# A change to a kernel

A Trainium2 kernel in raw Bass. Each change is traced through the code before it is run; then its result is given, and at the end why.

## The inputs

From the reference program:

~~~python
D_MODEL = 1024
BATCH = 1
SEQ = 256
DEPTH = 1
DEC_BATCH = 8
DEC_SEQ = 1
PAST_LEN = 2048
PAGE_SIZE = 128
D_CONV = D_MODEL
CONV_W = 3
N_RET_HEADS = 4
RET_DK = D_MODEL // N_RET_HEADS
RET_DV = 2 * RET_DK
RET_QK = N_RET_HEADS * RET_DK
RET_VDIM = N_RET_HEADS * RET_DV
RET_CHUNK = 128
ROPE_BASE = 10000.0
N_EXPERTS = 32
TOP_K = 4
D_FF = D_MODEL
SWIGLU_ALPHA = 1.702
SWIGLU_LIMIT = 7.0
EXPERT_BLOCK = 128
NORM_EPS = 1e-5
SPLIT_WIDTHS = (D_CONV, D_CONV, D_CONV, RET_QK, RET_QK, RET_VDIM, RET_VDIM, D_MODEL, D_MODEL)
N_IN_COLS = sum(SPLIT_WIDTHS)
kernel_name = "hybrid_conv_retention_moe_step"
_drawn_inputs = setup_inputs
def setup_inputs(seed: int = 0) -> dict:
    key = jax.random.key(seed)
    ks = jax.random.split(key, 20)
    f32 = jnp.float32
    nrm = lambda k, s, sc: jax.random.normal(k, s, f32) * sc
    return {
        "x_prompt": nrm(ks[0], (BATCH, SEQ, D_MODEL), 1.0),
        "x_sample": nrm(ks[1], (DEC_BATCH, DEC_SEQ, D_MODEL), 1.0),
        "state_conv": nrm(ks[2], (DEPTH, DEC_BATCH, CONV_W - 1, D_CONV), 0.5),
        "state_ret": nrm(ks[3], (DEPTH, DEC_BATCH, N_RET_HEADS, RET_DK, RET_DV), 0.1),
        "norm1": 1.0 + nrm(ks[4], (DEPTH, D_MODEL), 0.02),
        "w_in": nrm(ks[5], (DEPTH, D_MODEL, N_IN_COLS), D_MODEL ** -0.5),
        "conv_w": nrm(ks[6], (DEPTH, CONV_W, D_CONV), CONV_W ** -0.5),
        "w_a": nrm(ks[7], (DEPTH, D_CONV, D_MODEL), D_CONV ** -0.5),
        "w_b": nrm(ks[8], (DEPTH, RET_VDIM, D_MODEL), RET_VDIM ** -0.5),
        "w_o": nrm(ks[9], (DEPTH, D_MODEL, D_MODEL), D_MODEL ** -0.5),
        "norm2": 1.0 + nrm(ks[10], (DEPTH, D_MODEL), 0.02),
        "w_router": nrm(ks[11], (DEPTH, D_MODEL, N_EXPERTS), D_MODEL ** -0.5),
        "b_router": nrm(ks[12], (DEPTH, N_EXPERTS), 0.01),
        "w_e1": nrm(ks[13], (DEPTH, N_EXPERTS, D_MODEL, 2 * D_FF), D_MODEL ** -0.5),
        "b_e1": nrm(ks[14], (DEPTH, N_EXPERTS, 2 * D_FF), 0.02),
        "w_e2": nrm(ks[15], (DEPTH, N_EXPERTS, D_FF, D_MODEL), D_FF ** -0.5),
        "b_e2": nrm(ks[16], (DEPTH, N_EXPERTS, D_MODEL), 0.02),
        "norm_f": 1.0 + nrm(ks[17], (D_MODEL,), 0.02),
    }
def setup_inputs(seed=0):
    import zlib
    import numpy as np
    out = dict(_drawn_inputs(seed))
    spreads = {}
    factors = {'b_router': 2.813, 'b_e1': 5.501, 'b_e2': 6.277, 'norm_f': 2.87}
    for name, (base, spread) in spreads.items():
        noise = np.random.default_rng([zlib.crc32(name.encode()), seed]).standard_normal(out[name].shape)
        drawn = base * np.exp(spread * noise) if base else spread * noise
        out[name] = __import__('jax').numpy.asarray(drawn.astype(out[name].dtype))
    for name, factor in factors.items():
        out[name] = (out[name] * factor).astype(out[name].dtype)
    return out
~~~

## The kernel

This version passes the check below. Parts that the changes do not touch are left out, as marked.

~~~python
import concourse.bass as bass
from concourse import mybir
from contextlib import ExitStack
import numpy as np
F32 = mybir.dt.float32
BF16 = mybir.dt.bfloat16
I32 = mybir.dt.int32
ALU = mybir.AluOpType
ACT = mybir.ActivationFunctionType
AX = mybir.AxisListType
D = 1024
LP = 256
NS = 8
T = LP + NS
TT = 3
ROWS = (128, 128, NS)
KD = D // 128
H = 4
DK = D // H
DV = 2 * DK
NV = DV // 128
PAST = 2048
E = 32
TOP = 4
SLOTS = 64
PAIRS = E // 2
MAX_ROUNDS = -(-T // SLOTS)
ALPHA = 1.702
LIMIT = 7.0
EPS = 1e-5
PRIMED = 1
# ... lines 32 to 37 stand in the diff
SPLITS = ((0, 2, 0, D), (0, 0, 0, D), (1, 2, 0, D), (1, 0, 0, D),
          (0, 1, 0, D // 2), (0, 1, D // 2, D), (1, 1, 0, D // 2), (1, 1, D // 2, D))
# ... lines 40 to 50 left out
WIDE_SLOTS = RING_SLOTS + 2
# ... lines 52 to 54 left out
C_ID = 0
C_TRI = C_ID + 128
C_KDEC = C_TRI + 128
C_SLOT = C_KDEC + 2 * H
C_THR = C_SLOT + SLOTS
C_PICK = C_THR + MAX_ROUNDS
C_COS = C_PICK + E + 2
C_SIN, C_COSK, C_SINK = C_COS + T, C_COS + 2 * T, C_COS + 3 * T
C_MASK = C_COS + 4 * T
N_CONST = C_MASK + H * LP
# ... lines 65 to 112 left out
        for half in range(2):
# ... lines 114 to 120 left out
def filling_alone(r, half, n, last):
    late = slot_of(half, n) >= WIDE_SLOTS // 2
# ... lines 123 to 142 left out
def laid_out_tail(inputs):
    p = np.arange(128)
    same_row = (p[:, None] % 32 == p[None, :] % 32).astype(np.float32)
# ... lines 146 to 152 stand in the diff
def mixer_order():
    main = []
    def proj(name, work=3.6):
        main.extend([(("proj", name, j), work) for j in range(4)])
    for h in range(H):
# ... lines 158 to 168 stand in the diff
        if turned:
            main.insert(len(main) - 2, turned.pop())
# ... lines 171 to 174 left out
    now, last, n = 0.0, 0.0, 0
    values_at = {}
    for event, work in main:
# ... lines 178 to 195 left out
        if n < H * NS and n // NS in values_at and now - values_at[n // NS] > VALUES_TO_STEP \
# ... lines 197 to 200 left out
            last = now
# ... lines 202 to 204 left out
    for name in ("wa", "gb", "wb"):
        for g in range(2):
            order += [("proj", (name, g), j) for j in range(4)]
    at = {e: i for i, e in enumerate(order)}
# ... lines 209 to 215 stand in the diff
    def use(name, bank):
        count[bank] += 1
        plan[name] = (bank, count[bank])
# ... lines 219 to 241 left out
    for n, (t, g) in enumerate([(0, 0), (0, 1), (1, 0), (1, 1)]):
        use(("hT", t, g), 5 + n % 3)
    use("logits", 1)
# ... lines 245 to 253 stand in the diff
    plan, uses = bank_plan(order)
    ctx = ExitStack()
    with ctx:
        def sb(name, shape, dt=F32):
            return ctx.enter_context(nc.sbuf_tensor(name, shape, dt))
        def sem(name):
            return ctx.enter_context(nc.semaphore(name))
        ring = sb("ring", [128, RING, CH])
        hx = sb("hx", [128, TT, D])
        cst = sb("cst", [128, N_CONST])
# ... lines 264 to 266 left out
        router = sb("router", [128, KD, E])
# ... lines 268 to 272 left out
        arena = sb("arena", [128, 21700])
        def view(at, *dims):
            n = int(np.prod(dims))
            assert at + n <= 21700
            v = arena[:, at:at + n]
            if len(dims) == 2:
                v = v.rearrange("p (a b) -> p a b", a=dims[0])
            if len(dims) == 3:
                v = v.rearrange("p (a b c) -> p a b c", a=dims[0], b=dims[1])
            return v
# ... lines 283 to 289 left out
        sg = view(6592, 2, 4, T)
        qT = view(8704, 4, T)
# ... lines 292 to 307 stand in the diff
        cc = view(8704, 4, T)
        U = view(9760, 4, T + 2)
# ... lines 310 to 314 left out
        gbs = view(8704, KD, T)
        xn2 = [view(0, D), cst[:, C_COS:C_COS + D], view(1024, D)]
# ... lines 317 to 327 stand in the diff
        pick = view(2240, SLOTS).bitcast(BF16).rearrange("p (e s) -> p e s", e=2)
        xgT = view(0, KD, 128)
        gcl = view(1024, 2, 512)
        ucl = view(15072, 2, 512)
        sig = view(16096, 2, 512)
# ... lines 333 to 335 left out
        actT = view(17120, 2, 512)
        ysb = view(18144, D)
        pgT = view(21344, LP + 32)
# ... lines 339 to 355 left out
        psum = [ctx.enter_context(nc.psum_tensor(f"bank{n}", [128, 512], F32)) for n in range(8)]
        cos, sin = cst[:, C_COS:C_COS + T], cst[:, C_SIN:C_SIN + T]
        cosk, sink = cst[:, C_COSK:C_COSK + T], cst[:, C_SINK:C_SINK + T]
        ident = cst[:, C_ID:C_ID + 128]
# ... lines 360 to 363 left out
        v_kept_dram = nc.dram_tensor("v_kept", (len(DEFERRED), 128, 2, DV), F32, kind="Internal").ap()
        k_kept_dram = nc.dram_tensor("k_kept", (len(DEFERRED), 128, 2, DK), F32, kind="Internal").ap()
# ... lines 366 to 382 left out
        qk_ready = sem("qk_ready")
        vs_out = [sem("vs_out0"), sem("vs_out1")]
        gate_sig, st_out = sem("gate_sig"), sem("st_out")
# ... lines 386 to 388 left out
        vb_in = [sem(f"vb_in{n}") for n in range(2)]
        S_scaled, S_new, S_read = sem("S_scaled"), sem("S_new"), sem("S_read")
# ... lines 391 to 397 stand in the diff
        sumsq2, mean2, root2 = sem("sumsq2"), sem("mean2"), sem("root2")
        part_ready, rest_ready, parts_zero = sem("part_ready"), sem("rest_ready"), sem("parts_zero")
        h_decode, xps_ready = sem("h_decode"), sem("xps_ready")
        xn2_ready, below_max, gate_exp = sem("xn2_ready"), sem("below_max"), sem("gate_exp")
        selected, routed, rounds_ready = sem("selected"), sem("routed"), sem("rounds_ready")
# ... lines 403 to 405 left out
        pg_turned, pgT_ready = sem("pg_turned"), sem("pgT_ready")
        up_done, g_clip, u_clip, sig_ready, ug_ready, act_ready = (sem("up_done"), sem("g_clip"), sem("u_clip"),
                                                                   sem("sig_ready"), sem("ug_ready"), sem("act_ready"))
        act_turned, actT_ready, down_done = sem("act_turned"), sem("actT_ready"), sem("down_done")
        y_ready, y_hi_ready = sem("y_ready"), sem("y_hi_ready")
        combined, added, round_done = sem("combined"), sem("added"), sem("round_done")
        hs_zero, hs_ready, tail_in, pad_zero = sem("hs_zero"), sem("hs_ready"), sem("tail_in"), sem("pad_zero")
# ... lines 413 to 417 left out
        def fill(pe, name):
            bank, n = plan[name]
            if n > 1:
                pe.wait_ge(emptied[bank], n - 1)
            return psum[bank]
        def fills(ins, name):
            ins.then_inc(filled[plan[name][0]], 1)
        def read(eng, name):
            bank, n = plan[name]
            eng.wait_ge(filled[bank], n)
            return psum[bank]
        def empties(ins, name):
            ins.then_inc(emptied[plan[name][0]], 1)
        def was_read(eng, name):
            bank, n = plan[name]
            eng.wait_ge(emptied[bank], n)
        def was_filled(eng, name):
            bank, n = plan[name]
            eng.wait_ge(filled[bank], n)
# ... lines 437 to 440 left out
        def _(sp):
# ... lines 442 to 487 left out
            def load_pair(it, pair, half, first=False, alone=False, last=False):
# ... lines 489 to 502 left out
                for n in FIRST_ORDER if first else range(PAIR_CHUNKS):
                    at = slot_of(half, n)
# ... lines 505 to 527 left out
            sp.wait_ge(rounds_ready, 1)
            rounds = sp.value_load(rounds_i[0:1, 0:1], min_val=1, max_val=MAX_ROUNDS)
            with sp.If(rounds > 1):
                with sp.Fori(1, rounds) as r:
                    load_pair(r * PAIRS, 0, 0, alone=True)
                    load_rest(r)
# ... lines 534 to 541 stand in the diff
                sp.dma_start(o["y_sample"][:, 0, 256 * j:256 * (j + 1)], hs[32 * j:32 * j + NS, :]).then_inc(y_out, 16)
            sp.wait_ge(y_scaled, 1)
            sp.dma_start(o["y_prompt"][0, 0:128, :], hx[:, 0, :]).then_inc(y_out, 16)
            sp.wait_ge(y_scaled, 2)
            sp.dma_start(o["y_prompt"][0, 128:256, 0:512], hx[:, 1, 0:512]).then_inc(y_out, 16)
            sp.wait_ge(y_out, 16 * 7)
            sp.wait_ge(kept_out, 16 * len(DEFERRED))
        @block.gpsimd
        def _(pool):
            pool.memset(stat[:, :], 1.0).then_inc(const_set, 1)
            pool.memset(ones[:, :], 1.0).then_inc(const_set, 1)
# ... lines 553 to 593 left out
            pool.wait_ge(rT_ready, H)
            was_filled(pool, ("ss", H - 1))
            pool.memset(pgT[:, T:LP + 32], 0.0).then_inc(pad_zero, 1)
            pool.dma_start(b1[0:E, :], a["b_e1"][0]).then_inc(late_in, 16)
            pool.dma_start(b2[0:E, :], a["b_e2"][0]).then_inc(late_in, 16)
# ... lines 599 to 607 stand in the diff
            pool.memset(xps[:, :], 0.0).then_inc(parts_zero, 1)
            def rest(i):
# ... lines 610 to 615 left out
                else:
                    src, dst = xn2[t][0:n, lo:hi], xp[:, t, 2, lo:hi] if t < 2 else sample_part[0:n, 2, :]
                    pool.wait_ge(rest_ready, SPLITS.index((0, t, lo, hi)) + 1)
# ... lines 619 to 624 stand in the diff
            pool.wait_ge(rounds_ready, 1)
            rounds = pool.value_load(rounds_i[0:1, 0:1], min_val=1, max_val=MAX_ROUNDS)
            pool.wait_ge(routed, 1)
            with pool.Fori(0, rounds) as r:
                with pool.Fori(0, PAIRS) as pair:
                    it = r * PAIRS + pair
                    e = 2 * pair + 2
                    pool.wait_ge(P_ready, 2 * it + (2 + PRIMED))
                    pool.tensor_copy(rgc[:, :, :, :], rg[:, :, :, bass.ds(e, 2)]).then_inc(cols_ready, 1)
                    pool.wait_ge(pick_read, it + (1 + PRIMED))
                    pool.tensor_copy(pick[:, :, :],
                                     cst[:, bass.ds(e + C_PICK, 2)].rearrange("p (e o) -> p e o", o=1)
                                     .to_broadcast([128, 2, SLOTS])).then_inc(pick_ready, 1)
                pool.wait_ge(cols_ready, PAIRS * (r + 1))
# ... lines 639 to 646 left out
        def _(ac):
# ... lines 648 to 657 left out
            for event in order:
                what, *which = event
                if what == "prep":
                    n = which[0]
                    ac.wait_ge(S_in[n % 3], 16 * (n // 3 + 1))
                    ac.activation(S[n % 3], S[n % 3], ACT.Copy, scale=gamma(n // NS)).then_inc(S_scaled, 1)
                    continue
                if what == "dot":
# ... lines 666 to 668 left out
                    if n >= 2:
                        was_h, was_b = divmod(n - 2, NS)
                        if was_b == NS - 1:
# ... lines 672 to 689 stand in the diff
                            ac.wait_ge(vs_out[(h - 1) % 2], 64 * ((h - 1) // 2 + 1))
                        empties(ac.activation(vs_sb[:, :], bank[:, 0:128], ACT.Copy), event)
                elif what == "vs":
# ... lines 693 to 695 left out
                elif what == "kt":
                    bank = read(ac, event)
                    if h == H - 1:
                        ac.wait_ge(saved, 32)
                    for t in range(2):
                        ins = ac.activation(ktok[:, t, :], bank[:, DK * t:DK * (t + 1)], ACT.Copy,
                                            scale=cst[:, C_KDEC + 2 * h + t:C_KDEC + 2 * h + t + 1])
                    empties(ins, event)
                elif what == "out":
                    for g in range(2):
                        use = ("out", h, g)
                        bank = read(ac, use)
                        empties(ac.activation(rT[:, NV * h + 2 * g:NV * h + 2 * g + 2, 0:LP],
                                              bank[:, :].rearrange("p (a q) -> p a q", a=2), ACT.Copy), use)
# ... lines 710 to 725 stand in the diff
                    ac.dma_start(o["ret_prompt"][0, 0, h].rearrange("(k p) v -> p k v", p=128), st[:, :, :]).then_inc(st_out, 16)
                elif what == "sqr":
                    was_read(ac, ("rsT", h))
# ... lines 729 to 733 left out
                elif what == "ss":
# ... lines 735 to 737 left out
                    empties(ac.activation(rinv[:, :], bank[:, 0:T], ACT.Sqrt, scale=1.0 / DV, bias=stat[:, 15:16]), event)
                elif what == "ct":
# ... lines 740 to 746 stand in the diff
                            was_read(ac, ("ct", g))
                        ac.dma_start(o["conv_prompt"][0, 0], ctok[0:2, :]).then_inc(ctok_out, 16)
                        ac.dma_start(o["conv_sample"][0, :, 1, :], ctok[2:2 + NS, :]).then_inc(ctok_out, 16)
                elif what == "proj":
                    (name, g), j = which
                    if name == "g":
# ... lines 753 to 755 left out
                        ac.activation(sg[:, g % 2, j, :], bank[:, 0:T], ACT.Sigmoid).then_inc(gate_sig, 1)
# ... lines 757 to 782 left out
            use = ("wo", 2, 0)
# ... lines 784 to 799 left out
            ac.wait_ge(rest_ready, SPLITS.index((1, 2, 0, D)) + 1)
            ac.wait_ge(part_ready, SPLITS.index((1, 2, 0, D)) + 1)
            for part in range(3):
                ac.activation(xps[32 * part:32 * part + NS, :], sample_part[0:NS, part, :], ACT.Copy).then_inc(xps_ready, 1)
            ac.wait_ge(hs_zero, 1)
            for j in range(4):
                ac.activation(hs[32 * j:32 * j + NS, :], hx[0:NS, 2, 256 * j:256 * (j + 1)], ACT.Copy).then_inc(hs_ready, 1)
            for c in range(2):
                was_read(ac, ("wo", 1, c))
            ac.wait_ge(xps_ready, 3)
# ... lines 810 to 812 left out
            def low_half(g):
                ac.wait_ge(gathered, 2 * g + (1 + PRIMED))
# ... lines 815 to 850 stand in the diff
            for n, (t, c) in enumerate(ADD_TILES):
                ac.wait_ge(added, ADDS * PAIRS * rounds + (n + 2))
# ... lines 853 to 862 left out
                if n == 1:
                    ac.wait_ge(hs_summed, 1)
                    ac.activation(stat[:, 7:8], psum[3][:, 0:1], ACT.Sqrt, scale=1.0 / D, bias=stat[:, 15:16]).then_inc(hs_root, 1)
            ac.wait_ge(inv3, 2)
            ac.wait_ge(gained, 1)
            ac.activation(y_gained, y_gained, ACT.Copy, scale=stat[:, 11:12]).then_inc(y_last, 1)
# ... lines 869 to 875 stand in the diff
            for primed in (P_ready, xg_hi):
                v.sem_inc(primed, PRIMED)
            v.sem_inc(added, ADDS)
            def own(ins):
                steps[0] += 1
                ins.then_inc(dve, 1)
# ... lines 882 to 930 left out
            def rotate(event):
# ... lines 932 to 947 left out
                v.wait_ge(qk_ready, qk[0])
            qk = [0]
            for event in order:
                what, *which = event
                if what == "prep":
# ... lines 953 to 958 left out
                    v.scalar_tensor_tensor(S[n % 3][:, 1, :], vb[n % 2], ks[:, h % 2, NS + b:NS + b + 1],
                                           S[n % 3][:, 1, :], ALU.mult, ALU.add).then_inc(S_new, 1)
                elif what == "dot":
# ... lines 962 to 968 stand in the diff
                elif what == "step" and which[0] % NS == NS - 1:
                    h = which[0] // NS
                    empties(v.tensor_copy(rs_t[:, :], read(v, ("rs", h))[:, 0:128]), ("rs", h))
# ... lines 972 to 982 left out
                elif what == "ss":
# ... lines 984 to 991 left out
                        ins = v.tensor_tensor(rT[:, NV * h + j, :], rT[:, NV * h + j, :], sg[:, h % 2, j, :], ALU.mult)
# ... lines 993 to 1002 stand in the diff
                    settle()
                elif what == "sc":
# ... lines 1005 to 1008 left out
                    own(v.tensor_tensor(sc[:, 0:LP], bank[:, 0:LP], mask(h, LP), ALU.mult))
# ... lines 1010 to 1016 stand in the diff
                        was_read(v, ("proj", ("ch", g), j))
# ... lines 1018 to 1030 left out
                elif what == "proj":
                    (name, g), j = which
# ... lines 1033 to 1039 stand in the diff
                            normalize()
                        if (name, g, j) == ("q", 0, 3):
# ... lines 1042 to 1050 left out
                    elif name == "ch":
                        bank = read(v, event)
# ... lines 1053 to 1058 stand in the diff
                        empties(v.tensor_tensor(U[:, j, 2:T + 2], bank[:, 0:T], cc[:, j, :], ALU.mult), event)
                    elif name == "cb":
# ... lines 1061 to 1076 left out
            def turned(t, g):
                n = ROWS[t]
                use = ("hT", t, g)
# ... lines 1080 to 1209 left out
            rounds = v.value_load(rounds_i[0:1, 0:1], min_val=1, max_val=MAX_ROUNDS)
# ... lines 1211 to 1228 left out
            def activate(it, e):
                v.wait_ge(up_done, 2 * it + (e + 1))
                v.tensor_scalar(gcl[:, e, :], psum[2 * e][:, :], LIMIT, None, ALU.min).then_inc(g_clip, 1)
                v.tensor_scalar(ucl[:, e, :], psum[2 * e + 1][:, :], LIMIT, -LIMIT, ALU.min, ALU.max).then_inc(u_clip, 1)
                v.wait_ge(g_clip, 2 * it + e + 1)
                v.wait_ge(u_clip, 2 * it + e + 1)
                v.scalar_tensor_tensor(ucl[:, e, :], ucl[:, e, :], 1.0, gcl[:, e, :], ALU.add, ALU.mult).then_inc(ug_ready, 1)
                v.wait_ge(ug_ready, 2 * it + e + 1)
                v.wait_ge(sig_ready, 2 * it + e + 1)
                v.tensor_tensor(acts[:, e, :], ucl[:, e, :], sig[:, e, :], ALU.mult).then_inc(act_ready, 1)
            def expert_pair(r, pair, first=False):
                it = r * PAIRS + pair
                if not first:
                    add_results(it - 1)
                activate(it, 0)
                one_hots(it + 1, it + 1)
                activate(it, 1)
                high_half(it + 1)
                for e in range(2):
                    v.wait_ge(down_done, 2 * it + e + 1)
                    v.tensor_copy(ysb[SLOTS * e:SLOTS * (e + 1), 0:512], psum[Y_BANKS[e]][0:64, :]).then_inc(y_ready, 1)
            with v.Fori(0, rounds) as r:
                expert_pair(r, 0, first=True)
                v.wait_ge(hs_ready, 4)
                with v.Fori(1, PAIRS) as pair:
                    expert_pair(r, pair)
# ... lines 1255 to 1267 left out
        def _(pe):
            at = [0]
# ... lines 1270 to 1275 left out
            first = {}
# ... lines 1277 to 1310 left out
            for event in order:
# ... lines 1312 to 1381 left out
                elif what == "step":
                    n = which[0]
                    h, b = divmod(n, NS)
                    use = ("rs", h)
# ... lines 1386 to 1436 left out
            def route_logits(t, ks=range(KD)):
# ... lines 1438 to 1440 left out
                for g in range(2 if t < 2 else 1):
                    if 4 * g in ks:
                        was_read(pe, ("hT", t, g))
                for k in ks:
# ... lines 1445 to 1460 stand in the diff
                for j in range(4):
# ... lines 1462 to 1472 left out
            route_logits(2)
# ... lines 1474 to 1484 stand in the diff
                for s in range(t + 1):
# ... lines 1486 to 1515 left out
            rounds = pe.value_load(rounds_at, min_val=1, max_val=MAX_ROUNDS)
# ... lines 1517 to 1541 left out
            def expert_pair(r, pair, two, half, first=False, alone=False, last=False):
                it = r * PAIRS + pair
                g = it
                two = r * (PAIRS // 2) + two
                def slot_ready(n):
                    at = slot_of(half, n)
# ... lines 1548 to 1553 left out
                def first_layer(e, ks):
                    for k in ks:
                        if e == 0 and k in (0, 4):
                            pe.wait_ge(xg_hi if k else xg_lo, g + (1 + PRIMED))
                        n = W1_CHUNKS * e + k // W1_KS
                        if k >= 0 and k % W1_KS == 0:
                            slot_ready(n)
                        for q in range(2):
                            for side in range(2):
                                out = psum[2 * e + q][64 * side:64 * (side + 1), :]
                                c = D * q + 512 * side
                                if k < 0:
                                    pe.matmul(out, pick[:, e, :], bp[:, c:c + 512], start=True, stop=False)
                                else:
                                    ins = pe.matmul(out, xgT[:, k, 64 * e:64 * (e + 1)],
                                                    held(n, 2 * D * (k % W1_KS) + c), start=False, stop=k == KD - 1)
                        if k >= 0 and k % W1_KS == W1_KS - 1:
# ... lines 1571 to 1579 stand in the diff
                    first_layer(0, range(6, KD))
                pe.wait_ge(P_ready, 2 * g + (2 + PRIMED))
                for t, n in enumerate(ROWS):
                    ins = pe.transpose(psum[TURN_BANKS[0]][:, 128 * t:128 * t + n],
# ... lines 1584 to 1590 stand in the diff
                    pe.wait_ge(act_ready, 2 * it + e + 1)
                    for k in range(4):
                        ins = pe.transpose(psum[TURN_BANKS[e]][:, 128 * k:128 * (k + 1)], acts[:, e, 128 * k:128 * (k + 1)], ident)
                    ins.then_inc(act_turned, 1)
                def second_layer(e, fs):
                    if fs[0] == 0:
# ... lines 1597 to 1601 left out
                        pe.wait_ge(actT_ready, 2 * it + (e + 1))
                    for f in fs:
# ... lines 1604 to 1612 left out
                        if f % W2_FS == W2_FS - 1:
                            ins.then_inc(down_done if f == KD - 1 else chunk_used, 1)
                first_layer(1, range(-1, 4))
# ... lines 1616 to 1626 stand in the diff
                with pe.Fori(1, PAIRS // 2 - 1) as two:
                    expert_pair(r, two * 2, two, 0)
# ... lines 1629 to 1631 left out
                pe.wait_ge(xg_lo, PAIRS * r + (PAIRS + 1 + PRIMED))
                pe.wait_ge(xg_hi, PAIRS * r + (PAIRS + 1 + PRIMED))
# ... lines 1634 to 1636 left out
            pe.matmul(psum[3][:, 0:1], same_row, stat[:, 4:5], start=True, stop=True).then_inc(hs_summed, 1)
# ... lines 1638 to 1657 left out
~~~

## The check

Each version is built for the chip and then run in the instruction-level simulator with its race detector on. The run must end, and the outputs must be finite and agree with the reference within bounds. A version can fail by a data race, a semaphore race, a deadlock, NaN or inf, wrong values, a read of memory that it has not written, or a refusal by the build. The simulator fills memory that was never written with NaN and refuses most reads of bytes that still belong to an earlier tile. The race detector takes semaphore waits and drains, with what follows from them, as order. Queue order serves between TensorE's matmuls and transposes, except in the row-tile case below; on another engine it does not order a compute instruction's write after an earlier compute instruction's read, whatever the distance. It also counts as data races, when nothing orders them, two engines on one PSUM bank and 32-partition quadrant, reads included; two matmuls from different row tiles of one tiling mode into one bank and quadrant; and two Pool instructions in which different Q7 cores both read or both write the same 16 partitions, the cores being counted from each operand's start partition. A wait on an engine's compute instruction covers its earlier compute instructions. Most reads of SBUF or PSUM bytes last written under another tensor's name are refused, padding included.

## Change 1, to the kernel above

~~~diff
--- before.py
+++ after.py
@@ -32,6 +32,7 @@
 ADDS = 5
 ADD_BANKS = (3, 6, 7, 4, 2)
 TURN_BANKS = (5, 3)
+LATE_BANKS = (0, 1)
 Y_BANKS = (4, 2)
 ADD_TILES = ((0, 0), (0, 1), (1, 0), (1, 1))
 TILE_ORDER = (2, 0, 1)
@@ -146,7 +147,7 @@
     return np.concatenate([same_row, np.repeat(inputs["norm_f"].reshape(4, 256), 32, axis=0)], axis=1)
 PROJ_BANKS = 3
 RS_BANK, TURN_BANK, SUM_BANK = 3, 4, 5
-DEFERRED = (2, 3)
+DEFERRED = (0, 1, 2)
 STEP_EVERY = 6.2
 VALUES_TO_STEP = 18.0
 CONV_ORDER = (("cc", 0), ("ch", 0), ("cc", 1), ("cb", 0), ("ch", 1))
@@ -158,11 +159,16 @@
         if h % 2 == 0:
             proj(("q", h // 2))
             proj(("k", h // 2))
-        main.extend([(("v", h, 2), 2.2), (("vs", h), 0.0), (("v", h, 0), 7.0), (("qs", h), 0.0), (("kt", h), 0.5),
-                     (("sc", h), 1.4), (("v", h, 1), 7.0)])
-        proj(("g", h))
-        main.append((("out", h), 2.7))
-        main.append((("save", h), 0.0) if h in DEFERRED else (("st", h), 3.6))
+        main.extend([(("v", h, 2), 2.2), (("vs", h), 0.0), (("v", h, 0), 7.0), (("qs", h), 0.0)])
+        if h == 0:
+            main.append((("kt", h), 1.0))
+        main.extend([(("sc", h), 1.4), (("v", h, 1), 7.0)])
+        if h in DEFERRED:
+            proj(("g", h))
+            main.extend([(("out", h), 2.7), (("save", h), 0.0)])
+        else:
+            main.extend([(("kt", h), 1.0), (("out", h), 2.7), (("st", h), 3.6)])
+            proj(("g", h))
     turned = []
     for n, g in CONV_ORDER + (("ga", 0), ("cb", 1)):
         proj((n, g))
@@ -209,7 +215,7 @@
     assert len(at) == len(order)
     assert at["ss", H - 2] < at["proj", ("ga", 0), 0]
     for h in range(H - 2):
-        assert at["ss", h] < at["proj", ("g", h + 2), 0] and at["rsT", h] < at["qs", h + 2]
+        assert at["ss", h] < at["proj", ("g", h + 2), 0] and (h + 3 >= H or at["rsT", h] < at["qs", h + 3])
     return order
 def bank_plan(order):
     count, plan = [0] * 8, {}
@@ -245,9 +251,11 @@
     use("last_logits", 6)
     use("rank", 2)
     use("count", 1)
-    for i, h in enumerate(DEFERRED):
-        use(("st", h, 0), (0, 3)[i])
-        use(("st", h, 1), (4, 2)[i])
+    use(("st", 0, 0), 0)
+    use(("st", 0, 1), 4)
+    use(("kt", 1), 3)
+    use(("st", 1, 0), 3)
+    use(("st", 1, 1), 2)
     return plan, count
 def build(nc, a, o):
     order = mixer_order()
@@ -292,16 +300,16 @@
         kT = view(9760, 4, T)
         rot = view(10816, 4, T)
         v_sb = view(11872, 2, DV)
-        values = [v_sb, v_sb, v_sb, view(14000, 2, DV)]
+        values = [v_sb, view(14000, 2, DV), v_sb, view(14000, 2, DV)]
         vs_sb = view(12896, 128)
         ktok = view(13024, 2, DK)
         sc = view(13536, 384)
-        st = view(14000, 2, DV)
+        st = v_sb
         sq = view(15100, NV, T)
         rinv = view(16160, T)
         rq = view(16424, 2, DV)
         one_col = view(21576, 63)
-        qv = view(21640, 2, 2 * NS)
+        qv = view(21640, 3, 2 * NS)
         ks = view(17448, 2, 2 * NS)
         S = [view(17480 + 1024 * n, 2, DV) for n in range(3)]
         vb = [view(20552 + 512 * n, DV) for n in range(2)]
@@ -317,11 +325,13 @@
         hT = view(8704, KD, T)
         ws = view(0, D)
         route = view(19168, 20, E)
-        squares2 = [view(10816, D), view(10816 + 3 * D // 2, D), view(18144, D)]
+        squares2 = [view(10816, D), view(10816 + 3 * D // 2, D), view(0, D)]
         xp = view(10816, 3 * 2 * D // 2).bitcast(BF16).rearrange("p (t n d) -> p t n d", n=3, t=2)
-        v_kept = [view(15072, 2, DV), view(16096, 2, DV)]
-        k_kept = [view(17120, 2, DK), view(17632, 2, DK)]
-        st_kept = [cst[:, C_COS + at:C_COS + at + D].rearrange("p (k v) -> p k v", k=2) for at in (D, 0)]
+        v_kept = [view(15072, 2, DV), view(1024, 2, DV), hx[:, 2, :].rearrange("p (t v) -> p t v", t=2)]
+        kT_kept = [None, [arena[:, 18144 + at:18144 + at + DK] for at in (0, DK)],
+                   [arena[:, 14784:14784 + DK], router[:, :, :].rearrange("p k e -> p (k e)")]]
+        k_kept = [view(17120, 2, DK), view(18656, 2, DK), view(19168, 2, DK)]
+        st_kept = [view(16096, 2, DV)] + [cst[:, C_COS + at:C_COS + at + D].rearrange("p (k v) -> p k v", k=2) for at in (D, 0)]
         xps = view(13888, D // 2).bitcast(BF16)
         P = view(2048, TT * 2 * SLOTS // 2).bitcast(BF16).rearrange("p (t s) -> p t s", s=SLOTS)
         Pg = view(14400, TT * 2, SLOTS)
@@ -391,7 +401,10 @@
         rq_half, rq_ready, rq_used = sem("rq_half"), sem("rq_ready"), sem("rq_used")
         sq_ready, sq_half, sq_sum = sem("sq_ready"), sem("sq_half"), sem("sq_sum")
         rT_ready, ctok_out, merged_ready = sem("rT_ready"), sem("ctok_out"), sem("merged_ready")
-        saved, kept_in, kept_read = sem("saved"), sem("kept_in"), sem("kept_read")
+        saved, kept_read = sem("saved"), sem("kept_read")
+        kept_in = [sem(f"kept_in{h}") for h in DEFERRED]
+        ktok_ready = sem("ktok_ready")
+        kT_turned, late_ktok, late_state, late_read = sem("kT_turned"), sem("late_ktok"), sem("late_state"), sem("late_read")
         kept_out = sem("kept_out")
         prepared = sem("prepared")
         late_in = sem("late_in")
@@ -534,8 +547,9 @@
             sp.wait_ge(up_done, 2 * PAIRS * rounds)
             sp.dma_start(slots[0][:, 0:384], a["tail"]).then_inc(tail_in, 16)
             sp.dma_start(nfb, a["norm_f"].rearrange("(o n) -> o n", o=1).to_broadcast([128, D])).then_inc(tail_in, 16)
-            sp.wait_ge(kept_read, 2 * len(DEFERRED))
-            for i, h in enumerate(DEFERRED):
+            sp.wait_ge(kept_read, 4)
+            sp.wait_ge(late_read, 2 * rounds)
+            for i, h in ((1, 1), (2, 2)):
                 sp.dma_start(o["ret_prompt"][0, 0, h].rearrange("(k p) v -> p k v", p=128), st_kept[i]).then_inc(kept_out, 16)
             sp.wait_ge(hs_out, 1)
             for j in range(4):
@@ -599,9 +613,11 @@
             pool.dma_start(n2b[:, :], a["norm2"][0:1, :].to_broadcast([128, D])).then_inc(late_in, 16)
             pool.wait_ge(prepared, 1)
             pool.wait_ge(saved, 32 * len(DEFERRED))
-            for i in range(len(DEFERRED)):
-                pool.dma_start(v_kept[i], v_kept_dram[i]).then_inc(kept_in, 16)
-                pool.dma_start(k_kept[i], k_kept_dram[i]).then_inc(kept_in, 16)
+            pool.dma_start(v_kept[0], v_kept_dram[0]).then_inc(kept_in[0], 16)
+            pool.dma_start(k_kept[0], k_kept_dram[0]).then_inc(kept_in[0], 16)
+            for t in range(2):
+                pool.dma_start(kT_kept[1][t], k_kept_dram[1][:, t, :]).then_inc(kept_in[1], 16)
+            pool.dma_start(kT_kept[2][0], k_kept_dram[2][:, 0, :]).then_inc(kept_in[2], 16)
             pool.wait_ge(merged_ready, KD)
             pool.tensor_copy(pick[:, :, :], cst[:, C_PICK:C_PICK + 2].rearrange("p (e o) -> p e o", o=1)
                              .to_broadcast([128, 2, SLOTS])).then_inc(pick_ready, 1)
@@ -619,6 +635,12 @@
                 pool.tensor_tensor(dst, src, is_part, ALU.subtract).then_inc(rest_ready, 1)
             for i in range(4):
                 rest(i)
+            pool.wait_ge(xps_ready, 3)
+            pool.dma_start(v_kept[1], v_kept_dram[1]).then_inc(kept_in[1], 16)
+            pool.wait_ge(hs_ready, 4)
+            pool.dma_start(v_kept[2], v_kept_dram[2]).then_inc(kept_in[2], 16)
+            was_filled(pool, "last_logits")
+            pool.dma_start(kT_kept[2][1], k_kept_dram[2][:, 1, :]).then_inc(kept_in[2], 16)
             pool.wait_ge(gathered, 2 + PRIMED)
             for i in range(4, len(SPLITS)):
                 rest(i)
@@ -672,18 +694,16 @@
                             was_filled(ac, ("rs", was_h))
                         else:
                             ac.wait_ge(rq_used, (NS - 1) * was_h + was_b + 1)
-                    ac.activation(rq[:, n % 2, :], S[n % 3][:, 0, :], ACT.Copy, scale=qv[:, h % 2, b:b + 1]).then_inc(rq_half, 1)
+                    ac.activation(rq[:, n % 2, :], S[n % 3][:, 0, :], ACT.Copy, scale=qv[:, h % 3, b:b + 1]).then_inc(rq_half, 1)
                     continue
                 h = which[0]
                 if what == "v":
                     t = which[1]
                     bank = read(ac, event)
                     if t < 2:
-                        if t == 0 and h >= 1:
-                            if h == H - 1:
-                                ac.wait_ge(st_out, 16 * (H - len(DEFERRED)))
-                            else:
-                                was_filled(ac, ("st", h - 1, 1))
+                        if t == 0 and h >= 2:
+                            was_filled(ac, ("out", h - 2, 1))
+                            ac.wait_ge(saved, 32 * (h - 1))
                         empties(ac.activation(values[h][:, t, :], bank[:, :], ACT.Copy), event)
                     else:
                         if h >= 1:
@@ -710,16 +730,21 @@
                 elif what == "save":
                     for t in range(2):
                         was_read(ac, ("v", h, t))
-                    was_read(ac, ("kt", h))
-                    i = DEFERRED.index(h)
-                    ac.dma_start(v_kept_dram[i], values[h]).then_inc(saved, 16)
-                    ac.dma_start(k_kept_dram[i], ktok[:, :, :]).then_inc(saved, 16)
+                    ac.dma_start(v_kept_dram[h], values[h]).then_inc(saved, 16)
+                    if h == 0:
+                        was_read(ac, ("kt", h))
+                        ac.dma_start(k_kept_dram[h], ktok[:, :, :]).then_inc(saved, 16)
+                    else:
+                        hh = 2 * (h % 2)
+                        ac.wait_ge(qk_ready, 8 * (h // 2 + 1))
+                        ac.dma_start(k_kept_dram[h], kT[:, hh:hh + 2, 0:LP]).then_inc(saved, 16)
                 elif what == "st":
                     for g in range(2):
                         use = ("st", h, g)
                         bank = read(ac, use)
-                        if g == 0 and h >= 1:
-                            ac.wait_ge(st_out, 16 * h)
+                        if g == 0:
+                            was_filled(ac, ("out", H - 2, 1))
+                            ac.wait_ge(saved, 32 * len(DEFERRED))
                         empties(ac.activation(st[:, g, :], bank[:, :], ACT.Copy), use)
                     for g in range(2):
                         was_read(ac, ("st", h, g))
@@ -740,7 +765,7 @@
                     bank = read(ac, event)
                     if h == 0:
                         was_filled(ac, ("out", H - 1, 1))
-                        ac.wait_ge(saved, 32 * len(DEFERRED))
+                        was_filled(ac, ("st", H - 1, 1))
                     empties(ac.activation(ctok[0:NS + 2, 512 * h:512 * (h + 1)], bank[0:NS + 2, :], ACT.Copy), event)
                     if h == 1:
                         for g in range(2):
@@ -815,36 +840,59 @@
                 ac.activation(xgT[:, 0:4, :], psum[6][:, :].rearrange("p (k s) -> p k s", k=4), ACT.Copy).then_inc(xg_lo, 1)
             def state_half(i, g):
                 ac.activation(st_kept[i][:, g, :], read(ac, ("st", DEFERRED[i], g))[:, :], ACT.Copy).then_inc(kept_read, 1)
+            def ktok_half(i, t, bank):
+                return ac.activation(k_kept[i][:, t, :], bank[:, DK * t:DK * (t + 1)], ACT.Copy,
+                                     scale=cst[:, C_KDEC + 2 * i + t:C_KDEC + 2 * i + t + 1])
             ac.wait_ge(xn2_ready, 4)
             state_half(0, 0)
             state_half(0, 1)
             low_half(0)
             ac.wait_ge(below_max, 1)
             ac.activation(route[:, 3:6, :], route[:, 3:6, :], ACT.Exp).then_inc(gate_exp, 1)
+            ac.wait_ge(kept_read, 2)
+            ac.dma_start(o["ret_prompt"][0, 0, 0].rearrange("(k p) v -> p k v", p=128), st_kept[0]).then_inc(st_out, 16)
             split(1, 1, 0, D // 2)
             split(1, 1, D // 2, D)
+            bank = read(ac, ("kt", 1))
+            for t in range(2):
+                ins = ktok_half(1, t, bank)
+            empties(ins, ("kt", 1))
             ac.wait_ge(rest_ready, len(SPLITS))
             state_half(1, 0)
             state_half(1, 1)
+            ac.wait_ge(st_out, 32)
             ac.wait_ge(rounds_ready, 1)
             rounds = ac.value_load(rounds_i[0:1, 0:1], min_val=1, max_val=MAX_ROUNDS)
+            def expert_pair(r, pair, late=False):
+                it = r * PAIRS + pair
+                ac.wait_ge(pg_turned, it + (1 + PRIMED))
+                ac.wait_ge(pad_zero, 1)
+                ac.activation(pgT[:, 0:T], psum[TURN_BANKS[0]][:, 0:T], ACT.Copy).then_inc(pgT_ready, 1)
+                for e in range(2):
+                    ac.wait_ge(g_clip, 2 * it + e + 1)
+                    ac.activation(sig[:, e, :], gcl[:, e, :], ACT.Sigmoid, scale=ALPHA).then_inc(sig_ready, 1)
+                    if late and e == 1:
+                        for g in range(2):
+                            ac.wait_ge(late_state, 2 * r + g + 1)
+                            ac.activation(st_kept[2][:, g, :], psum[LATE_BANKS[g]][:, :], ACT.Copy).then_inc(late_read, 1)
+                    if e == 0:
+                        low_half(it + 1)
+                    ac.wait_ge(act_turned, 2 * it + e + 1)
+                    ac.activation(actT[:, e, :], psum[TURN_BANKS[e]][:, :], ACT.Copy).then_inc(actT_ready, 1)
+                    if late and e == 0:
+                        ac.wait_ge(routed, 1)
+                        ac.wait_ge(kT_turned, r + 1)
+                        for t in range(2):
+                            ktok_half(2, t, psum[LATE_BANKS[1]]).then_inc(late_ktok, 1)
+                for e in range(2):
+                    ac.wait_ge(down_done, 2 * it + e + 1)
+                    ac.activation(ysb[SLOTS * e:SLOTS * (e + 1), 512:1024], psum[Y_BANKS[e]][64:128, :], ACT.Copy)\
+                        .then_inc(y_hi_ready, 1)
             with ac.Fori(0, rounds) as r:
-                with ac.Fori(0, PAIRS) as pair:
-                    it = r * PAIRS + pair
-                    ac.wait_ge(pg_turned, it + (1 + PRIMED))
-                    ac.wait_ge(pad_zero, 1)
-                    ac.activation(pgT[:, 0:T], psum[TURN_BANKS[0]][:, 0:T], ACT.Copy).then_inc(pgT_ready, 1)
-                    for e in range(2):
-                        ac.wait_ge(g_clip, 2 * it + e + 1)
-                        ac.activation(sig[:, e, :], gcl[:, e, :], ACT.Sigmoid, scale=ALPHA).then_inc(sig_ready, 1)
-                        if e == 0:
-                            low_half(it + 1)
-                        ac.wait_ge(act_turned, 2 * it + e + 1)
-                        ac.activation(actT[:, e, :], psum[TURN_BANKS[e]][:, :], ACT.Copy).then_inc(actT_ready, 1)
-                    for e in range(2):
-                        ac.wait_ge(down_done, 2 * it + e + 1)
-                        ac.activation(ysb[SLOTS * e:SLOTS * (e + 1), 512:1024], psum[Y_BANKS[e]][64:128, :], ACT.Copy)\
-                            .then_inc(y_hi_ready, 1)
+                expert_pair(r, 0)
+                expert_pair(r, 1, late=True)
+                with ac.Fori(2, PAIRS) as pair:
+                    expert_pair(r, pair)
             ac.activation(stat[:, 13:14], stat[:, 12:13], ACT.Sqrt)
             ac.wait_ge(added, ADDS * PAIRS * rounds + 1)
             ac.activation(squares3[:, 4, 0:256], hs[:, :], ACT.Square, accum_out=stat[:, 4:5]).then_inc(hs_squared, 1)
@@ -869,7 +917,6 @@
             ac.wait_ge(y_last, 1)
             ac.dma_start(o["y_prompt"][0, 128:256, 512:D], y_gained).then_inc(y_out, 16)
             ac.wait_ge(row0_out, 16)
-            ac.wait_ge(st_out, 16 * (H - len(DEFERRED)))
         @block.vector
         def _(v):
             steps = [0]
@@ -962,7 +1009,7 @@
                     n = which[0]
                     h, b = divmod(n, NS)
                     v.wait_ge(rq_half, n + 1)
-                    v.scalar_tensor_tensor(rq[:, n % 2, :], S[n % 3][:, 1, :], qv[:, h % 2, NS + b:NS + b + 1],
+                    v.scalar_tensor_tensor(rq[:, n % 2, :], S[n % 3][:, 1, :], qv[:, h % 3, NS + b:NS + b + 1],
                                            rq[:, n % 2, :], ALU.mult, ALU.add).then_inc(rq_ready, 1)
                     v.wait_ge(rq_ready, n + 1)
                     v.sem_inc(S_read, 1)
@@ -993,10 +1040,10 @@
                     ins.then_inc(rT_ready, 1)
                 elif what == "qs":
                     h = which[0]
-                    if h >= 2:
-                        was_filled(v, ("rs", h - 2))
+                    if h >= 3:
+                        was_filled(v, ("rs", h - 3))
                     for half in range(2):
-                        own(v.tensor_copy(qv[:, h % 2, NS * half:NS * (half + 1)], qT[:, 2 * (h % 2) + half, LP:T]))
+                        own(v.tensor_copy(qv[:, h % 3, NS * half:NS * (half + 1)], qT[:, 2 * (h % 2) + half, LP:T]))
                         v.tensor_copy(ks[:, h % 2, NS * half:NS * (half + 1)], kT[:, 2 * (h % 2) + half, LP:T])\
                             .then_inc(qs_ready, 1)
                     v.wait_ge(qs_ready, 2 * (h + 1))
@@ -1010,7 +1057,8 @@
                     empties(v.tensor_tensor(sc[:, LP:384], bank[:, LP:384], mask(h, 128), ALU.mult), event)
                 elif what == "taps":
                     g = which[0]
-                    v.wait_ge(saved, 32 * len(DEFERRED))
+                    was_filled(v, ("st", H - 1, 1))
+                    v.wait_ge(st_out, 16)
                     def tap(j, i):
                         return par[:, 4 * g + j, R_CONV + i:R_CONV + i + 1]
                     for j in range(4):
@@ -1033,7 +1081,8 @@
                     if name in ("q", "k"):
                         if (name, g, j) == ("q", 1, 0):
                             was_filled(v, ("sc", 1))
-                            was_filled(v, ("kt", 1))
+                        if (name, g, j) == ("k", 1, 1):
+                            v.wait_ge(saved, 64)
                         if j % 2 == 1:
                             rotate(event)
                         if (name, g, j) == ("q", 0, 1):
@@ -1053,6 +1102,7 @@
                         was_read(v, ("proj", ("cc", g), j))
                         if (g, j) == (0, 0):
                             was_filled(v, ("out", H - 1, 1))
+                            v.wait_ge(saved, 32 * len(DEFERRED))
                             own(v.memset(U[:, :, 0:2], 0.0))
                         if (g, j) == (1, 0):
                             was_filled(v, ("ct", 0))
@@ -1445,16 +1495,22 @@
                     ins = pe.matmul(psum[plan[bank_of_logits(t)][0]][0:rows, E * t:E * (t + 1)], hT[:, k, 128 * t:128 * t + rows],
                                     router[:, k, :], start=k == 0, stop=k == KD - 1)
                 return ins
-            def final_states(first, last):
-                pe.wait_ge(kept_in, 32 * len(DEFERRED))
+            def final_states(i, first, last):
+                pe.wait_ge(kept_in[i], 16 * (2, 3)[i])
                 for step in range(first, last):
-                    i, g, t = step // 4, step // 2 % 2, step % 2
+                    g, t = divmod(step, 2)
                     use = ("st", DEFERRED[i], g)
                     bank = fill(pe, use) if t == 0 else psum[plan[use][0]]
                     ins = pe.matmul(bank[:, :], k_kept[i][:, t, 128 * g:128 * (g + 1)], v_kept[i][:, t, :],
                                     start=t == 0, stop=t == 1)
                     if t == 1:
                         fills(ins, use)
+            def turn_kept(i, bank):
+                for t in range(2):
+                    for half in range(2):
+                        ins = pe.transpose(bank[:, DK * t + 128 * half:DK * t + 128 * (half + 1)],
+                                           kT_kept[i][half][:, 128 * t:128 * (t + 1)], ident)
+                return ins
             bank = fill(pe, ("wo", 2, 0))
             for k in range(KD):
                 pe.wait_ge(merged_ready, k + 1)
@@ -1474,11 +1530,11 @@
             fills(route_logits(0), "logits")
             route_logits(1, range(0, 4))
             out_product(1, 1, range(4, 8))
-            final_states(0, 1)
+            final_states(0, 0, 1)
             turn(1, 1)
-            final_states(1, 2)
+            final_states(0, 1, 2)
             fills(route_logits(1, range(4, 8)), "last_logits")
-            final_states(2, 4)
+            final_states(0, 2, 4)
             pe.wait_ge(selected, 2)
             bank = fill(pe, "rank")
             for t, rows in enumerate(ROWS):
@@ -1571,9 +1627,12 @@
                             ins.then_inc(up_done if k == KD - 1 else chunk_used, 1)
                 pe.wait_ge(pick_ready, g + 1)
                 if first:
-                    first_layer(0, range(-1, KD))
+                    first_layer(0, range(-1, 4))
+                    pe.wait_ge(kept_in[1], 48)
+                    fills(turn_kept(1, fill(pe, ("kt", 1))), ("kt", 1))
+                    first_layer(0, range(4, KD))
                     pe.wait_ge(added, ADDS * it + ADDS)
-                    final_states(4, 8)
+                    final_states(1, 0, 4)
                 else:
                     first_layer(0, range(-1, 6))
                     combine(it - 1)
@@ -1584,7 +1643,7 @@
                                        Pg[0:n, 2 * t:2 * t + 2, :].rearrange("p e s -> p (e s)"), ident[0:n, 0:n])
                 ins.then_inc(pg_turned, 1)
                 if first:
-                    pe.wait_ge(kept_read, 2 * len(DEFERRED))
+                    pe.wait_ge(kept_read, 4)
                     pe.wait_ge(rest_ready, len(SPLITS))
                 pe.wait_ge(added, ADDS * it + ADDS)
                 def turn_acts(e):
@@ -1616,11 +1675,23 @@
                 gather(g + 1)
                 pe.wait_ge(pgT_ready, it + 1)
                 turn_acts(0)
+                if alone:
+                    pe.wait_ge(kept_in[2], 48)
+                    turn_kept(2, psum[LATE_BANKS[1]]).then_inc(kT_turned, 1)
                 first_layer(1, range(4, KD))
+                if alone:
+                    pe.wait_ge(late_ktok, 2 * r + 2)
+                    for g in range(2):
+                        for t in range(2):
+                            ins = pe.matmul(psum[LATE_BANKS[g]][:, :], k_kept[2][:, t, 128 * g:128 * (g + 1)],
+                                            v_kept[2][:, t, :], start=t == 0, stop=t == 1)
+                        ins.then_inc(late_state, 1)
                 second_layer(0, range(0, 4))
                 turn_acts(1)
                 second_layer(0, range(4, KD))
                 second_layer(1, range(0, KD))
+                if alone:
+                    pe.wait_ge(late_read, 2 * r + 2)
             with pe.Fori(0, rounds) as r:
                 expert_pair(r, 0, 0, 0, first=True)
                 expert_pair(r, 1, 0, 1, alone=True)
~~~

### Trace

1. The diff, hunk by hunk.
 - `LATE_BANKS = (0, 1)` is new, and `DEFERRED` becomes (0, 1, 2).
 - `mixer_order` keeps `kt` only for heads 0 and 3. Heads 0 to 2 get `save` and head 3 gets `st`.
 - The order assertion is loosened. The bank plan gains `("kt", 1)` on bank 3 and `st` for heads 0 and 1 on 0/4 and 3/2.
 - Views: `values` alternates 11872 and 14000, `st = v_sb`, `qv` has three slots, and `squares2[2]` moves to 0. `v_kept`, `kT_kept`, `k_kept` and `st_kept` are laid out anew.
 - Semaphores: `kept_in` becomes three, and `kT_turned`, `late_ktok`, `late_state` and `late_read` are new.
 - SP's final waits change. Pool's loads are split, with three later loads added.
 - ScalarE: changed waits for values, `save`, `st` and `ct`, then `ktok_half` and a late block in pair 1.
 - VectorE: `qv` modulo 3 and waits on `saved`, `st` and `st_out`.
 - TensorE: `final_states(i, ...)`, `turn_kept`, and the work in pairs 0 and 1.

2. Space and shapes. `qv` ends at 21640 + 48 = 21688, under 21700. `one_col` ends at 21639 and `pgT` at 21632, so neither meets it. `kT_kept[2][0]` is 14784 to 15040; `Pg` ends at 14784 and `ucl` begins at 15072. `router` flattened is 256 wide, equal to DK. All of these are legal.

3. Does `ac.wait_ge(saved, 32 * (h - 1))` at `v(2, 0)` admit increments of head 1's save in place of head 0's? Both saves are already issued, so up to 64 can arrive.
 - VectorE's `if (name, g, j) == ("k", 1, 1): v.wait_ge(saved, 64)` comes earlier in `order`.
 - The events run k11, k12, k13, v22, v20. If the three projection banks are taken in turn (those lines are left out), `v(2, 0)` reuses the bank of k12, which VectorE empties after that wait.
 - All 64 have then landed before ScalarE gets there. At `v(3, 0)` the value 64 is already reached, so head 2's increments change nothing. It closes on that reuse.

4. Is `kT` overwritten under a save? Head 1's save reads slots 2 and 3. The next rotation into `kT` is at k(1, 1), behind `saved` 64. Head 2's save is covered by `v.wait_ge(saved, 32 * len(DEFERRED))` before `U`. `st = v_sb` is written behind `was_filled(ac, ("out", H - 2, 1))` and all 96 of `saved`. This closes.

5. DMA counts. `kept_in[0]` gets 32. `kept_in[1]` gets two turned halves and one values load, 48. `kept_in[2]` gets 16 + 16 + 16 = 48. The consumers wait for 32, 48 and 48. The Trainium skill says only the full count shows that all data landed, and each wait asks for the full sum.

6. Late block, pair 1, round 0, it = 1.
 - TensorE's `turn_acts(0)` waits `act_ready` 3, so VectorE has read banks 0 and 1. Then `turn_kept(2, psum[1])` gives `kT_turned` 1.
 - ScalarE makes two `ktok_half`, so `late_ktok` is 2; TensorE waits for 2 and fills banks 0 and 1.
 - ScalarE waits `late_state` 1 and 2 and gives `late_read` 2, which TensorE awaits at the pair's end.
 - ScalarE's wait on `late_state` follows `g_clip` for e = 1, fed by `first_layer(1, range(4, KD))`, which precedes the late matmuls. There is no cycle.

7. Do the new kept views overlap memory live in pair 0? Each is taken against the expert views.
 - `k_kept[1]` at 18656 to 19168 lies in `ysb` (18144 to 19168). `ysb` is first written after `down_done`, which follows `final_states(1, 0, 4)` on TensorE. Closed by that wait.
 - `st_kept[0]` at 16096 lies in `sig`. ScalarE waits `st_out` 32 before its loop, so the outgoing DMA has finished. Closed.
 - `v_kept[1] = view(1024, 2, DV)` covers 1024 to 2048. `gcl = view(1024, 2, 512)` covers exactly the same words.

8. Who orders the two uses of 1024 to 2048? TensorE in pair 0 runs `first_layer(0, range(-1, 4))`, the turn of head 1, then `first_layer(0, range(4, KD))`. At k = 7 that carries `ins.then_inc(up_done if k == KD - 1 else chunk_used, 1)`, so `up_done` becomes 1. Only after this come `pe.wait_ge(added, ADDS * it + ADDS)` and `final_states(1, 0, 4)`, whose four matmuls read `v_kept[i][:, t, :]`.

9. VectorE enters `expert_pair(r, 0, first=True)`, which skips `add_results` and calls `activate(0, 0)`. That has `v.wait_ge(up_done, 1)` and then `v.tensor_scalar(gcl[:, e, :], psum[2 * e][:, :], LIMIT, None, ALU.min)`, writing 1024 to 1536. These are the words of `v_kept[1][:, 0, :]`, read by steps t = 0 for both halves g.

10. Could another wait hold VectorE back until the matmuls are done?
 - The `added` wait holds TensorE, not VectorE, and it is already met at 5 by `v.sem_inc(added, ADDS)`.
 - `kept_in[1]` orders only the load before the matmuls.
 - `filled` for `("st", 1, 1)` is read by ScalarE in `state_half(1, 1)`, not by `activate`.
 - The write to `gcl` precedes `g_clip`, so ScalarE's later position does not delay it.
 - Lines 1211 to 1228 are left out and unchanged. The printed lines give VectorE no wait for the state matmuls.
 - In the old layout head 3's values were at 16096, in `sig`, and ScalarE read the states before writing `sig`. The new address 1024 has no such guard.
 The engines run independently, so a completed `up_done` covers TensorE's earlier matmuls and not the four that follow. The suspicion stands: a write after read without order.

11. Remaining places. `v_kept[2]` replaces `hx[:, 2, :]` after `hs_ready` 4, which covers the copies into `hs`. `kT_kept[2][1]` replaces `router` after `last_logits` is filled. `k_kept[2]` overlays `route` behind `routed`. The load of `v_kept[1]` over `xn2[2]` comes after Pool's own sample-row remainders and `xps_ready` 3.

12. Weighing. The counts, the late block and the saves close on the printed waits. The overlap of `v_kept[1]` with `gcl` is met in the first expert pair of round 0: VectorE is released by `up_done` at the very point where TensorE goes on to read the kept values. The forecast is a data race between VectorE's clip into `gcl` and TensorE's state matmuls of head 1. Wrong values in head 1's final state would be only its consequence.

Verdict before the run: it fails with a data race (chance of passing: 6 in 100).

### Result

The version failed with a data race.

~~~text
RaceCondition: Single-core race (core 0)
WRITE(arena) without proper synchronization with prior op READ(arena) which is PE instruction #1373, but this WRITE is only synchronized with PE instructions through #1370.
Prior Instruction I-4589 :  PE Matmult wait:S[emptied2]>=35 out=[dt.float32@bank2_set:[[512, 128], [1, 512]]] in=[dt.float32@arena_set+1024:[[21700, 128], [1, 512]], dt.float32@arena_set+18784:[[21700, 128], [1, 128]]] start_tensor_calc=True stop_tensor_calc=False tile_size=(128, 128) tile_position=(0, 0) 
Current Instruction I-2637 : DVE TensorScalarPtr wait:S[up_done]>=R[DVE_tmp_2634] out=[dt.float32@arena_set+1024:[[21700, 128], [1, 512]]] in=[dt.float32@bank0_set:[[512, 128], [1, 512]], 7] op0=AluOpType.min reverse0=False op1=AluOpType.bypass reverse1=False apply_transpose=False is_tensor_scalar_addr=False is_scalar_tensor_tensor=False is_tensor_tensor_scan=False negate_second_output=False  update:S[g_clip]++1
~~~

## Trying a fix

Steps 8 to 10 found this fault. PE #1373 is a `final_states(1, 0, 4)` matmul reading `v_kept[1]` at arena+1024; DVE I-2637 is the `gcl` clip, ordered only through #1370 by `up_done`. A repair must make VectorE await the filled bank of `("st", 1, 1)`, counted per round.

~~~diff
--- before.py
+++ after.py
@@ -1299,4 +1299,5 @@
                     v.tensor_copy(ysb[SLOTS * e:SLOTS * (e + 1), 0:512], psum[Y_BANKS[e]][0:64, :]).then_inc(y_ready, 1)
             with v.Fori(0, rounds) as r:
+                v.wait_ge(filled[plan["st", 1, 1][0]], r + plan["st", 1, 1][1])
                 expert_pair(r, 0, first=True)
                 v.wait_ge(hs_ready, 4)
~~~

The last state matmul of head 1 fills bank 2, so the wait covers all four reads of both halves of `v_kept[1]` before either clip. TensorE reaches them with `added` primed at 5 and bank 3 emptied by ScalarE, so no cycle shows in the printed lines. `fills` runs once a round, matching `r`. The remaining risk is a second fault in the late block or the left-out lines that this race hid. Chance of passing: 80 in 100.

The patched version deadlocked.

~~~text
DeadlockException: Deadlock detected!
simulate(): machine quiescent with 5 timeline(s) still parked — deadlock:
  The program has branches, so an instruction said to be still to come may never run.
  Core 0: SP is stuck at I-6064 (UnconditionalBranch, just after kernel.py:560): kept_out (Sem195) is 32 and must be >= 48. Everything found on this core that adds to it has run; SP I-730 (DMACopy, kernel.py:553) is the last in program order.
  Core 0: PE is stuck at I-6072 (EventSemaphore, just after kernel.py:1709): barrier_Pool_Activation_PE_DVE_SP_release (Sem97) is 0 and must be >= 1. PL I-6079 (EventSemaphore) would add 4, but comes 1 instruction after I-6078, where PL is stuck.
[cut]
~~~

### A second try, on top of the first

The first fault is gone, and another one that it hid now shows: the run got past the `gcl` clip and stuck only at the end of the kernel. SP waits with `kept_out` at 32 where 48 is asked. The closing line `sp.wait_ge(kept_out, 16 * len(DEFERRED))` was left unchanged, while the change made `DEFERRED` three heads long. SP's loop `for i, h in ((1, 1), (2, 2)):` sends only heads 1 and 2 with `kept_out`, 16 each, so 32 is the most it can reach. Head 0 goes out from ScalarE on `st_out`, where `ac.wait_ge(st_out, 32)` already awaits it together with head 3. PE, parked at the final barrier, only follows from SP's wait. The repair must ask for two DMAs; step 5 counted `kept_in` but not this semaphore.

~~~diff
--- before.py
+++ after.py
@@ -560,5 +560,5 @@
             sp.dma_start(o["y_prompt"][0, 128:256, 0:512], hx[:, 1, 0:512]).then_inc(y_out, 16)
             sp.wait_ge(y_out, 16 * 7)
-            sp.wait_ge(kept_out, 16 * len(DEFERRED))
+            sp.wait_ge(kept_out, 16 * 2)
         @block.gpsimd
         def _(pool):
~~~

The wait for 32 is exactly the sum of the two DMAs of SP, both issued, so it closes and still covers both transfers in full. Heads 0 and 3 remain covered by `st_out` 32. The message shows the increments at 32 and the other printed engine at the end barrier, which speaks against a further deadlock. What is left is the comparison of values, which this run never reached, with a small risk in the kept states. Chance of passing: 93 in 100.

The patched version passed the check.

The pass bears out both waits together: the run of the first try shows `gcl` no longer racing, the last that the count of 32 ends the kernel and the values agree; the patched version was not run on a chip. The patch cures both faults and gives up the overlap of VectorE's first clips with the state matmuls, in every round. The filled bank that the first try calls for is not the only order possible. Issuing `final_states(1, 0, 4)`, with its wait on `added` still before it, ahead of `first_layer(0, range(4, KD))` would put the reads under `up_done`; that was not tried.

## Why change 1 failed

A completed increment on a matmul or transpose covers TensorE's instructions up to the one that carries it, not later ones. In the passing kernel head 3's values lay in `sig`, and ScalarE wrote `sig` only after `state_half(1, 1)`. The Trainium skill's overview calls unsynchronised access by independent engines a real hazard, so a chip would be exposed too.

A wait for more than all its increments can add never ends.

The trace in hindsight. The forecast was right. Steps 7 to 10 decided it.

Step 12 is false in "The counts, the late block and the saves close on the printed waits". The first run of the tries showed `kept_out` short of the count that SP asks for, a hang that the race had hidden. Step 5 counted `kept_in` but not this semaphore.

Step 3 rests on left-out lines for bank order. Step 10 relied on unseen VectorE lines, and the first message settles that doubt.

To carry over. When a buffer moves onto another view's words, check that the new owner's writes are ordered after every read of the old contents, including reads issued after the increment that the owner already waits for; when a list such as `DEFERRED` grows, recount each wait that uses its length.
